# A change to a kernel

A Trainium2 kernel in Tile for eight cores. Each change is traced through the code before it is run; then its result is given, and at the end why.

## The inputs

From the reference program:

~~~python
D_MODEL = 2048
BATCH = 1
SEQ = 512
DEPTH = 1
ATTN_HEADS = 8
ATTN_QK_DIM = 64
ATTN_V_DIM = 2 * ATTN_QK_DIM
ATTN_QK_WIDTH = ATTN_HEADS * 2 * ATTN_QK_DIM
ATTN_WIDTH = ATTN_HEADS * ATTN_V_DIM
Q_BLOCK = 128
MLSTM_HEADS = 4
MLSTM_QK_DIM = 128
MLSTM_V_DIM = 256
MLSTM_QK_WIDTH = MLSTM_HEADS * MLSTM_QK_DIM
MLSTM_WIDTH = MLSTM_HEADS * MLSTM_V_DIM
CONV_WIDTH = 4
CHUNK = 64
N_MEM = 256
CROSS_HEADS = 4
CROSS_HEAD_DIM = 128
CROSS_WIDTH = CROSS_HEADS * CROSS_HEAD_DIM
D_FF = 4 * D_MODEL
EPS = 1e-6
IN_WIDTHS = (ATTN_QK_WIDTH, ATTN_QK_WIDTH, ATTN_WIDTH, 2 * MLSTM_QK_WIDTH, MLSTM_WIDTH, MLSTM_WIDTH, MLSTM_HEADS, MLSTM_HEADS, D_MODEL, D_MODEL)
IN_WIDTH = sum(IN_WIDTHS)
kernel_name = "hybrid_diffattn_mlstm_gated_block"
_drawn_inputs = setup_float32
def setup_float32(seed: int = 0) -> dict:
    key = jax.random.key(0)
    ks = iter(jax.random.split(key, 40))
    f32 = jnp.float32
    def normal(shape, scale):
        return jax.random.normal(next(ks), shape, f32) * scale
    def gain(shape):
        return 1.0 + normal(shape, 0.02)
    L = DEPTH
    return {
        "x": normal((BATCH, SEQ, D_MODEL), 1.0),
        "mem": normal((BATCH, N_MEM, D_MODEL), 1.0),
        "norm_mix": gain((L, D_MODEL)),
        "w_in": normal((L, D_MODEL, IN_WIDTH), D_MODEL ** -0.5),
        "b_igate": normal((L, MLSTM_HEADS), 0.1),
        "b_fgate": jnp.broadcast_to(jnp.linspace(3.0, 6.0, MLSTM_HEADS, dtype=f32), (L, MLSTM_HEADS)) + normal((L, MLSTM_HEADS), 0.1),
        "conv_w": normal((L, CONV_WIDTH, 2 * MLSTM_QK_WIDTH), CONV_WIDTH ** -0.5),
        "conv_b": normal((L, 2 * MLSTM_QK_WIDTH), 0.02),
        "lam_q1": normal((L, ATTN_QK_DIM), 0.1),
        "lam_k1": normal((L, ATTN_QK_DIM), 0.1),
        "lam_q2": normal((L, ATTN_QK_DIM), 0.1),
        "lam_k2": normal((L, ATTN_QK_DIM), 0.1),
        "attn_norm": gain((L, ATTN_V_DIM)),
        "mlstm_norm": gain((L, MLSTM_WIDTH)),
        "w_attn_br": normal((L, ATTN_WIDTH, D_MODEL), ATTN_WIDTH ** -0.5),
        "w_mlstm_br": normal((L, MLSTM_WIDTH, D_MODEL), MLSTM_WIDTH ** -0.5),
        "w_out": normal((L, D_MODEL, D_MODEL), D_MODEL ** -0.5),
        "norm_cross": gain((L, D_MODEL)),
        "norm_mem": gain((L, D_MODEL)),
        "w_cq": normal((L, D_MODEL, CROSS_WIDTH), D_MODEL ** -0.5),
        "w_ckv": normal((L, D_MODEL, 2 * CROSS_WIDTH), D_MODEL ** -0.5),
        "w_co": normal((L, CROSS_WIDTH, D_MODEL), CROSS_WIDTH ** -0.5),
        "norm_mlp": gain((L, D_MODEL)),
        "w_up": normal((L, D_MODEL, D_FF), D_MODEL ** -0.5),
        "w_down": normal((L, D_FF, D_MODEL), D_FF ** -0.5),
        "norm_final": gain((D_MODEL,)),
    }
def setup_float32(seed=0):
    import zlib
    import numpy as np
    out = dict(_drawn_inputs(seed))
    spreads = {}
    factors = {'norm_mix': 3.127,
     'b_igate': 64.0,
     'conv_b': 8.0,
     'lam_k1': 8.0,
     'lam_q2': 8.0,
     'attn_norm': 7.312,
     'mlstm_norm': 8.0,
     'norm_cross': 8.0,
     'norm_mem': 8.0,
     'norm_mlp': 9.848,
     'norm_final': 7.45}
    for name, (base, spread) in spreads.items():
        noise = np.random.default_rng([zlib.crc32(name.encode()), seed]).standard_normal(out[name].shape)
        drawn = base * np.exp(spread * noise) if base else spread * noise
        out[name] = __import__('jax').numpy.asarray(drawn.astype(out[name].dtype))
    for name, factor in factors.items():
        out[name] = (out[name] * factor).astype(out[name].dtype)
    return out
def setup_inputs():
    return {k: jnp.asarray(v).astype(jnp.bfloat16) for k, v in setup_float32(0).items()}
~~~

## The kernel

This version passes the check below. Parts that the changes do not touch are left out, as marked.

~~~python
from contextlib import ExitStack, contextmanager
import numpy as np
import concourse.bass as bass
import concourse.tile as tile
from concourse import mybir
F = mybir.ActivationFunctionType
A = mybir.AluOpType
AX = mybir.AxisListType
BF = mybir.dt.bfloat16
FH = mybir.dt.float16
F32 = mybir.dt.float32
D, S, NK = 2048, 512, 16
# ... lines 13 to 47 left out
def kernel(tc, ins, outs):
    nc = tc.nc
    V, T, SC, P, SY = nc.vector, nc.tensor, nc.scalar, nc.gpsimd, nc.sync
    out = outs[0]
    nbt, mmt = _tables()
    nb_d = nc.inline_tensor(nbt, name="negbias_tab")
    mm_d = nc.inline_tensor(mmt, name="mmask_tab")
# ... lines 55 to 86 stand in the diff
            if not hit:
                break
            o = max(q[1] for q in hit)
        o = (o + 31) // 32 * 32
        placed.append((o, o + b, t0, t1))
        OFF[nm] = (o, b)
    PLAN_END = max(q[1] for q in placed)
    with ExitStack() as es:
        tpid = T.partition_id()
        cst = es.enter_context(tc.sbuf_pool(name="cst", bufs=1))
        big = es.enter_context(tc.sbuf_pool(name="big", bufs=1))
        pp = es.enter_context(tc.psum_pool(name="pp", bufs=1))
        PB = {"acc": 2, "sp": 2, "ml": 2, "wt": 1, "po": 1}
        cnt = {}
        def pt_(tag, shape=(128, 512), dt=F32):
            return pp.tile(list(shape), dt, name=tag, tag=tag, bufs=PB[tag])
        def acc(shape=(128, 512), dt=F32):
            return pt_("acc", shape, dt)
        def ct(shape, dt=F32, name="c"):
            return cst.tile(list(shape), dt, name=name)
        def sb(name, shape, dt, slot=None):
            return big.tile(list(shape), dt, name=name, offset=OFF[slot or name][0])
# ... lines 109 to 112 left out
        def fs():
            return rot("fs", 4, [128, 520], F32)
        def ld(t, src):
            return SY.dma_start(out=t, in_=src)
# ... lines 117 to 119 left out
        def ldk(t, src, n):
            st = t.shape[1] // n
            for q in range(n):
                ld(t[:, q * st:(q + 1) * st, :], src[:, q * st:(q + 1) * st, :])
        xr = sb("xr", [128, 4, D], BF)
# ... lines 125 to 128 left out
        SC.dma_start(out=xr[:, :, 0:512], in_=xv[:, :, 0:512])
        for i, nm in enumerate(("norm_mix", "norm_mem")):
            ld(g4[16 * i:16 * i + 16, :], ins[nm][0].rearrange("(k p) -> k p", p=128))
        SC.dma_start(out=xr[:, :, 512:1024], in_=xv[:, :, 512:1024])
        ld(xr[:, :, 1024:1536], xv[:, :, 1024:1536])
        SC.dma_start(out=xr[:, :, 1536:2048], in_=xv[:, :, 1536:2048])
        wmqk = sb("wmqk", [128, NK, 128], BF)
        wv1 = sb("wv1", [128, NK, 136], BF)
        waq = sb("waq", [128, NK, 128], BF)
        wak = sb("wak", [128, NK, 128], BF)
        wv2 = sb("wv2", [128, NK, 256], BF)
        negb = sb("negb", [128, 512], F32)
# ... lines 141 to 143 left out
        lamv = sb("lamv", [128, 4, 64], BF)
        mmask = sb("mmask", [128, 128], F32)
# ... lines 146 to 172 left out
        wga = sb("wga", [128, NK, 256], BF)
        ldk(wga, wslice(O_GA, 256), 8)
        wgm = sb("wgm", [128, NK, 256], BF)
        ldk(wgm, wslice(O_GM, 256), 8)
        xo = sb("xo", [128, 4, 256], BF)
        ld(xo[:], ins["x"][0, :, bass.ds(pid * 256, 256)].rearrange("(t p) f -> p t f", p=128))
        mbuf = sb("memb", [128, 4, D], BF)
# ... lines 180 to 184 left out
        wckv = sb("wckv", [128, NK, 128], BF)
        ldk(wckv, ins["w_ckv"][0].rearrange("(k p) n -> p k n", p=128), 4)
        wab = sb("wab", [128, 8, 256], BF)
        ldk(wab, ins["w_attn_br"][0].rearrange("(k p) n -> p k n", p=128), 2)
        wmb = sb("wmb", [128, 8, 256], BF)
        ldk(wmb, ins["w_mlstm_br"][0].rearrange("(k p) n -> p k n", p=128), 2)
        wout = sb("wout", [128, NK, 256], BF)
        ldk(wout, ins["w_out"][0].rearrange("(k p) n -> p k n", p=128), 8)
        wcq = sb("wcq", [128, 2, 512], BF)
# ... lines 194 to 202 left out
        onesf = sb("onesf", [128, 128], F32)
        V.memset(onesf[:], 1.0)
        mhalf = ct([128, 8], F32, "mhalf")
# ... lines 206 to 227 left out
        xT = sb("xT", [128, NK, 512], FH)
# ... lines 229 to 231 left out
        SC.activation(out=warm[:], in_=mhalf[:, 0:1], func=F.Copy)
        def squares(q):
            for t in range(4):
                src = xr[:, t, q * 512:(q + 1) * 512]
# ... lines 236 to 263 left out
        Rx = sb("Rx", [128, 512], F32)
# ... lines 265 to 271 left out
        tri = sb("tri", [128, 128], F32)
        lt = sb("lt", [128, 2, 64], F32)
# ... lines 274 to 281 left out
        class Plan:
# ... lines 283 to 285 left out
            def add(self, prio, gen, ready=0.0):
                t = {"g": gen, "r": ready, "p": prio, "q": None}
                self._next(t)
                self.th.append(t)
# ... lines 290 to 293 left out
            def sig(self, key, delay=0.0):
                self.ev[key] = self.end + self.lag + delay
            def rel(self, tag):
                self.slots[tag].append(self.end + self.lag)
            def run_until(self, keys):
                while not keys or not all(k in self.ev for k in keys):
                    for t in self.th:
                        while t["q"] is not None and t["q"][0] == "W" and t["q"][1] in self.ev:
                            t["r"] = max(t["r"], self.ev[t["q"][1]])
                            self._next(t)
                    self.th = [t for t in self.th if t["q"] is not None]
                    c = []
                    for n, t in enumerate(self.th):
                        kind, what = t["q"][:2]
                        if kind == "E":
                            c.append((max(t["r"], self.free[what]), 1, t["p"], n, t))
                        elif kind == "A" and self.slots[what]:
                            c.append((max(t["r"], min(self.slots[what])), 0, t["p"], n, t))
                    if not c:
                        assert not keys and not self.th, (keys, [(t["p"], t["q"]) for t in self.th])
                        break
                    s0, kind, _, _, t0 = min(c)
                    if kind == 0:
                        tag = t0["q"][1]
                        self.slots[tag].remove(min(self.slots[tag]))
                        t0["r"] = s0
                        self._next(t0)
                        continue
                    e = t0["q"][1]
# ... lines 323 to 335 stand in the diff
        def W(key):
            return ("W", key)
        def Q(tag):
            return ("A", tag)
        def PE(c):
            return ("E", "PE", c)
        def mm(n, cnt=1):
            return PE(cnt * max(0.03, n * 0.000513))
        def DV(n, k=0.00104):
            return ("E", "DVE", 0.07 + n * k)
# ... lines 346 to 353 stand in the diff
        @contextmanager
        def exchange(dests):
            with tc.collective(replica_groups=G8, shared_outs=[d[:] for d in dests], sems=len(dests)) as cc:
                for d, s in zip(dests, cc.sems):
                    sem_of[id(d)] = s
                def send(dst, src, pat=AG, kind="repeat"):
                    sm = sem_of[id(dst)]
                    inc = cc.remote_dma_broadcast_einops(dst[:], src, remote_sem=sm, **{kind: pat})
                    cc.wait_inc(sm, inc, acquire=[dst[:]])
                yield send
        def gemm_g(ps, wt, c0, n0=0, n=512):
            for k0 in range(0, NK, 4):
                yield mm(n, 4)
                for k in range(k0, k0 + 4):
                    T.matmul(ps[:], lhsT=wt[:, k, c0:c0 + 128], rhs=xT[:, k, n0:n0 + n], start=(k == 0), stop=(k == NK - 1))
        def gemm_t(ps, wt, t, n):
            for k0 in range(0, NK, 4):
                yield mm(n, 4)
                for k in range(k0, k0 + 4):
                    T.matmul(ps[:], lhsT=xT[:, k, t * 128:(t + 1) * 128], rhs=wt[:, k, :], start=(k == 0), stop=(k == NK - 1))
        def bcast_g(cols, n, pb):
            yield PE(0.27 * n)
            for t in range(n):
                T.matmul(pb[:, t * 128:(t + 1) * 128], lhsT=cols[:, t:t + 1].to_broadcast([128, 128]), rhs=identf[:], start=True, stop=True)
        qkA = sb("qkA", [128, 8, 512], FH)
        attA = sb("attA", [128, 8, 512], FH)
        hmA = sb("hmA", [128, 8, 512], FH)
        ssA = ct([128, 8, 4], F32, "ssA")
        vm1 = sb("vm1", [128, 4, 129], FH)
        gz = ct([128, 4, 8], F32, "gz")
        va = sb("va", [128, 4, 128], FH)
        tho = sb("tho", [128, 4, 128], FH)
        qT = sb("qT", [128, 512], FH)
        kT = sb("kT", [128, 512], FH)
        Mx = sb("Mx", [128, 512], F32)
        acol = ct([128, 4], F32, "acol")
        Em = ct([128, 4], F32, "Em")
        hf = sb("hf", [128, 4, 128], FH)
        attf = sb("attf", [128, 512], F32)
        sqa = sb("sqa", [128, 512], BF)
        xoT = ct([128, 2, 512], BF, "xoT")
        tgs, yA, s1A, cqA, coA, x2A = {}, {}, {}, {}, {}, {}
# ... lines 396 to 436 left out
        def conv_g():
            yield Q("acc")
            ps = acc()
            yield W("x")
            yield from gemm_g(ps, wmqk, 0)
            sig("mqk_gemm")
            yield W("Rx")
# ... lines 444 to 447 left out
            V.tensor_mul(u[:, 3:515], ps[:], Rx[:])
            rel("acc")
            yield Q("ml")
            pcv = pt_("ml")
            yield mm(512, 4)
            for j in range(4):
                T.matmul(pcv[:], lhsT=cds[j][:], rhs=u[:, j:j + 512], start=(j == 0), stop=(j == 3))
            th = fs()[:].bitcast(FH)[:, 0:512]
            yield AC(512)
            SC.activation(out=th, in_=pcv[:], func=F.Tanh, scale=0.5, bias=hcb[:])
            yield DV(128)
            V.tensor_scalar_add(out=th, in0=th, scalar1=1.0)
            mqk = sb("mqk", [128, 512], FH)
            yield DV(570)
            V.scalar_tensor_tensor(out=mqk[:], in0=pcv[:], scalar=cols[:, 0:1], in1=th, op0=A.add, op1=A.mult)
# ... lines 463 to 469 stand in the diff
            for t in range(4):
                yield Q("sp")
                pv = pt_("sp", (128, 136))
                yield from gemm_t(pv, wv1, t, 136)
                S_.fork(0.5, v1e_g(t, pv))
            for t in range(4):
# ... lines 476 to 481 left out
            yield AC(1900)
            SC.activation(out=la[:], in_=gif[:, 1, :], func=F.Abs)
            SC.activation(out=la[:], in_=la[:], func=F.Exp, scale=-1.0)
            SC.activation(out=la[:], in_=la[:], func=F.Ln, bias=1.0)
# ... lines 486 to 490 left out
            V.tensor_tensor_scan(out=lx[:, 1:4], data0=onesf[:, 0:3], data1=lf[:, 0:3], initial=0.0, op0=A.mult, op1=A.add)
# ... lines 492 to 533 left out
        def mE_g():
            yield W("Mx")
            for t in range(4):
# ... lines 537 to 541 left out
                ee = rot("ee", 4, [128, 512], F32)
# ... lines 543 to 549 left out
        def mlstm_g():
            yield W("qk")
            pts = []
            for t in range(4):
# ... lines 554 to 561 left out
                pt = rot("pt", 4, [128, 512], FH)
# ... lines 563 to 565 left out
                pts.append(pt)
            yield W("vm1")
            yield W("Em")
            yield Q("ml")
            yield Q("ml")
            pn = [pt_("ml", (128, 2, 129)) for _ in range(2)]
            yield mm(129, 10)
            for jt in range(4):
                for t in range(jt + 1):
                    T.matmul(pn[jt // 2][:, jt % 2, :], lhsT=pts[t][:, (jt - t) * 128:(jt - t + 1) * 128], rhs=vm1[:, t, :], start=(t == 0), stop=(t == jt))
            rden = ct([128, 4], F32, "rden")
            yield AC(60)
            for h in range(2):
                SC.activation(out=rden[:, 2 * h:2 * h + 2].unsqueeze(2), in_=pn[h][:, :, 128:129], func=F.Abs)
            yield DV(190)
            V.tensor_max(rden[:], rden[:], Em[:])
            V.reciprocal(rden[:], rden[:])
            ssm = ct([128, 4], F32, "ssm")
            yield AC(1400)
            for jt in range(4):
                jm = rot("jm", 2, [128, 128], F32)
# ... lines 587 to 593 stand in the diff
            rel("ml")
            rel("ml")
            sig("hf")
        def hm_g():
            yield W("hf")
            for t in range(4):
                yield W(f"tho{t}")
            hg = sb("hg", [128, 4, 128], FH)
            yield DV(512)
            V.scalar_tensor_tensor(out=hg[:], in0=tho[:], scalar=1.0, in1=hf[:], op0=A.add, op1=A.mult)
            yield W("ss")
            ssp = ct([128, 4], F32, "ssp")
            yield DV(20)
            V.tensor_reduce(out=ssp[:], in_=ssA[:, bass.ds((vpid // 2) * 2, 2), :].rearrange("p a b -> p b a"), axis=AX.X, op=A.add)
            rm = yield from rsq_g(ssp[:], 4, 1.0 / 256, "rm")
            yield Q("ml")
            tp = pt_("ml", (128, 512), FH)
            for jt in range(4):
                yield DV(30)
                V.tensor_scalar_mul(out=hg[:, jt, :], in0=hg[:, jt, :], scalar1=rm[:, jt:jt + 1])
            yield mm(128, 4)
            for jt in range(4):
                T.transpose(tp[:, 128 * jt:128 * jt + 128], hg[:, jt, :], identh[:])
            hmT = sb("hmT", [128, 512], FH)
            yield DV(330)
            V.tensor_scalar_mul(out=hmT[:], in0=tp[:], scalar1=gml[:])
# ... lines 620 to 626 stand in the diff
                yield W(f"a{key}go")
                yield Q("acc")
                ps = acc()
                yield from gemm_g(ps, wt, 0)
                S_.fork(0.5, aqke_g(ps, key))
        def aqke_g(ps, key):
            yield W("Rx")
            yield DV(512)
            if key == "q":
                V.scalar_tensor_tensor(out=qT[:], in0=ps[:], scalar=-0.125, in1=Rx[:], op0=A.mult, op1=A.mult)
            else:
                V.tensor_mul(kT[:], ps[:], Rx[:])
            rel("acc")
            sig(key)
        def v2_g():
            yield W("v2go")
            for t in range(4):
                tag = ("acc", "po")[t % 2]
                yield Q(tag)
                pv = pt_(tag, (128, 256))
                yield from gemm_t(pv, wv2, t, 256)
# ... lines 648 to 659 left out
        def attS_g(i, m):
# ... lines 661 to 665 left out
                sp = pt_("sp")
# ... lines 667 to 678 left out
                dd = rot("dd", 4, [128, 128], FH)
# ... lines 680 to 689 left out
        def attW_g():
# ... lines 691 to 710 left out
            po = pt_("po")
            yield mm(128, 10)
            for i in range(4):
                for b in range(i + 1):
                    T.matmul(po[:, 128 * i:128 * i + 128], lhsT=va[:, b, :], rhs=wTs[i][:, b * 128:(b + 1) * 128], start=(b == 0), stop=(b == i))
            yield AC(512)
            SC.activation(out=sqa[:], in_=po[:], func=F.Square)
            S_.fork(1, attf_g(po))
            yield Q("sp")
            pss = pt_("sp", (128, 4))
            yield PE(0.1)
            for t in range(4):
                T.matmul(pss[:, t:t + 1], lhsT=sqa[:, 128 * t:128 * t + 128], rhs=onesb[:, 0:1], start=True, stop=True)
            ra = yield from rsq_g(pss[:], 4, 1.0 / 128, "ra")
            rel("sp")
            yield Q("sp")
            pb = pt_("sp")
            yield from bcast_g(ra, 4, pb)
            attT = sb("attT", [128, 512], FH)
            yield W("attf")
            yield DV(560)
            V.scalar_tensor_tensor(out=attT[:], in0=pb[:], scalar=gat[:], in1=attf[:], op0=A.mult, op1=A.mult)
# ... lines 733 to 739 stand in the diff
            rel("po")
            sig("attf")
        mss = ct([128, 2, 2], F32, "mss")
        def memsq_g():
            yield W("memgo")
            for t in range(2):
                for q in range(2):
                    jmm = sb("jmm", [128, 1024], BF)
                    yield AC(1000)
                    SC.activation(out=jmm[:], in_=memr[:, t, 1024 * q:1024 * q + 1024], func=F.Square, accum_out=mss[:, t, q:q + 1])
            ms2 = ct([128, 2], F32, "ms2")
            yield DV(10)
            V.tensor_reduce(out=ms2[:], in_=mss[:], axis=AX.X, op=A.add)
            rmem = yield from rsq_g(ms2[:], 2, 1.0 / D, "rmem")
            yield Q("wt")
            pbm = pt_("wt", (128, 256))
            yield from bcast_g(rmem, 2, pbm)
            Rm = sb("Rm", [128, 256], F32)
            yield DV(256)
            V.tensor_copy(Rm[:], pbm[:])
            rel("wt")
            for k in range(NK):
                yield W(f"mt{k}")
            yield W("ckvgo")
            yield Q("po")
            pc = pt_("po", (128, 256))
            for k0 in range(0, NK, 4):
                yield mm(256, 4)
                for k in range(k0, k0 + 4):
                    T.matmul(pc[:], lhsT=wckv[:, k, :], rhs=memT[:, k, :], start=(k == 0), stop=(k == NK - 1))
            ck = sb("ck", [128, 256], FH)
            yield DV(256)
            V.tensor_mul(ck[:], pc[:], Rm[:])
            rel("po")
# ... lines 774 to 780 stand in the diff
                yield Q("ml")
                tp = pt_("ml", (128, 256), BF)
                yield mm(128, 2)
                for t in range(2):
                    T.transpose(tp[:, t * 128:(t + 1) * 128], memr[:, t, k * 128:(k + 1) * 128], identb[:])
                if par:
                    yield DV(190)
                    V.tensor_scalar_mul(out=memT[:, k, :], in0=tp[:], scalar1=gT[:, 16 + k:17 + k])
                else:
                    yield AC(280)
                    SC.activation(out=memT[:, k, :], in_=tp[:], func=F.Copy, scale=gT[:, 16 + k:17 + k])
                rel("ml")
                sig(f"mt{k}")
        wcqh = wcq[:].bitcast(FH)
        def xo_g():
            yield W("xogo")
            for j in range(2):
                yield Q("ml")
                tp = pt_("ml", (128, 512), BF)
                yield mm(128, 4)
                for t in range(4):
                    T.transpose(tp[:, t * 128:(t + 1) * 128], xo[:, t, j * 128:(j + 1) * 128], identb[:])
# ... lines 803 to 811 left out
        cv = [None]
        def cv_g():
            yield W("ck")
            cv[0] = sb("cv", [128, 2, 4, 128], FH)
# ... lines 816 to 825 left out
        def gates_g(h):
            yield W(f"g{h}go")
            for gi, wt in enumerate((wga, wgm)):
                for j in range(2):
                    yield Q("acc")
                    ps = acc((128, 256))
# ... lines 832 to 836 left out
        def gatee_g(ps, h, gi, j):
            zg = rot("zg", 2, [128, 256], F32)
# ... lines 839 to 841 left out
            tg = sb(f"tg{4 * h + 2 * gi + j}", [128, 256], FH)
# ... lines 843 to 846 left out
        def y_g(h):
# ... lines 848 to 853 left out
            ya = sb(f"ya{h}", [128, 2, 256], F32)
            for j in range(2):
                yield Q("acc")
                ps = acc((128, 256))
                for k0 in (0, 4):
                    yield mm(256, 4)
                    for k in range(k0, k0 + 4):
                        T.matmul(ps[:], lhsT=wab[:, k, 128 * j:128 * j + 128], rhs=attA[:, k, hs], start=(k == 0), stop=(k == 7))
                yield DV(256)
                V.scalar_tensor_tensor(out=ya[:, j, :], in0=tgs[h, 0, j][:], scalar=1.0, in1=ps[:], op0=A.add, op1=A.mult)
                rel("acc")
            yield W("hm")
            for j in range(2):
                yield Q("acc")
                ps = acc((128, 256))
                for k0 in (0, 4):
                    yield mm(256, 4)
                    for k in range(k0, k0 + 4):
                        T.matmul(ps[:], lhsT=wmb[:, k, 128 * j:128 * j + 128], rhs=hmA[:, k, hs], start=(k == 0), stop=(k == 7))
                ym = sb(f"ym{h}{j}", [128, 256], F32)
                yield DV(256)
                V.scalar_tensor_tensor(out=ym[:], in0=tgs[h, 1, j][:], scalar=1.0, in1=ps[:], op0=A.add, op1=A.mult)
                rel("acc")
                yb = sb(f"yb{h}{j}", [128, 256], FH)
                yield DV(256)
# ... lines 879 to 885 stand in the diff
            yield W("xo")
            yield Q("acc")
            yield Q("acc")
            po = [acc((128, 256)), acc((128, 256))]
            for jj in range(2):
                yield W(f"y{h}{jj}")
                for j in range(2):
                    for k0 in (0, 4):
                        yield mm(256, 4)
                        for k in range(k0, k0 + 4):
                            T.matmul(po[j][:], lhsT=wout[:, 2 * k + jj, 128 * j:128 * j + 128], rhs=yA[h, jj][:, k, :], start=(jj == 0 and k == 0), stop=(jj == 1 and k == 7))
            x1b = sb(f"x1b{h}", [128, 2, 256], FH)
            sq1 = sb(f"sq1{h}", [128, 2, 256], BF)
            for j in range(2):
                yield DV(256)
                V.scalar_tensor_tensor(out=x1b[:, j, :], in0=po[j][:], scalar=0.5, in1=xoT[:, j, hs], op0=A.mult, op1=A.add)
            sig(f"x1b{h}")
            aw[h, "x1b"] = x1b
            for j in range(2):
                yield AC(256)
                SC.activation(out=sq1[:, j, :], in_=x1b[:, j, :], func=F.Square)
            yield Q("ml")
            pss = pt_("ml", (128, 256))
            yield mm(256, 2)
            for j in range(2):
                T.matmul(pss[:], lhsT=onesb[:], rhs=sq1[:, j, :], start=(j == 0), stop=(j == 1))
            s1s = sb(f"s1s{h}", [128, 8, 32], F32)
            yield AC(256)
            SC.activation(out=s1s[:].rearrange("p a b -> p (a b)"), in_=pss[:], func=F.Copy)
# ... lines 915 to 921 stand in the diff
            rel("acc")
            rel("acc")
            sig(f"x1{h}")
        def cq_g(h):
            yield W(f"x1b{h}")
            x1b = aw[h, "x1b"]
            cqS = sb(f"cqS{h}", [128, 8, 4, 32], FH)
            for g in range(2):
                yield Q("sp")
                pqs = pt_("sp", (128, 2, 256))
                yield mm(256, 4)
                for a in range(2):
                    for j in range(2):
                        T.matmul(pqs[:, a, :], lhsT=wcqh[:, j, 128 * (2 * g + a):128 * (2 * g + a) + 128], rhs=x1b[:, j, :], start=(j == 0), stop=(j == 1))
                yield AC(256)
                SC.activation(out=cqS[:, :, 2 * g, :], in_=pqs[:, 0, :].rearrange("p (s t) -> p s t", s=8), func=F.Copy)
                yield DV(256)
                V.tensor_copy(cqS[:, :, 2 * g + 1, :], pqs[:, 1, :].rearrange("p (s t) -> p s t", s=8))
# ... lines 940 to 946 stand in the diff
            yield DV(256)
            V.tensor_reduce(out=s1t[:], in_=s1A[h][:].rearrange("p r t -> p t r"), axis=AX.X, op=A.add)
            yield Q("sp")
            psr = pt_("sp", (128, 1))
            yield PE(0.1)
            for d in range(4):
                T.matmul(psr[32 * d:32 * d + 32, :], lhsT=s1t[0:1, :], rhs=identf[0:1, 0:1], start=True, stop=True, skip_group_check=True, tile_position=(0, 32 * d))
            rc = yield from rsq_g(psr[:], 1, 1.0 / D, f"rc{h}")
            rel("sp")
# ... lines 956 to 960 left out
        def cross_g(h):
            yield W(f"cq{h}")
            yield Q("ml")
            pq = pt_("ml", (128, 128))
            yield mm(128, 8)
            for r in range(8):
                T.matmul(pq[:], lhsT=identh[:], rhs=cqA[h][:, r, :], start=(r == 0), stop=(r == 7))
            cqT = sb(f"cqT{h}", [128, 128], FH)
# ... lines 969 to 985 left out
            cp = sb(f"cp{h}", [128, 256], FH)
# ... lines 987 to 991 left out
            cd = sb(f"cd{h}", [128, 128], FH)
            yield DV(200)
            V.reciprocal(cr[:], cl[:])
            V.tensor_scalar_mul(out=cd[:], in0=identh[:], scalar1=cr[:])
            yield Q("po")
            tp = pt_("po", (128, 2, 128))
            yield mm(128, 2)
            for mt in range(2):
                T.matmul(tp[:, mt, :], lhsT=cp[:, mt * 128:(mt + 1) * 128], rhs=cd[:], start=True, stop=True)
            cpT = sb(f"cpT{h}", [128, 2, 128], FH)
            yield DV(256)
            V.tensor_copy(cpT[:], tp[:])
            rel("po")
            yield W("cv")
            yield Q("ml")
            pco = pt_("ml", (128, 4, 32))
            yield PE(0.24)
            for g in range(4):
                for mt in range(2):
                    T.matmul(pco[:, g, :], lhsT=cv[0][:, mt, g, :], rhs=cpT[:, mt, 32 * g:32 * g + 32], start=(mt == 0), stop=(mt == 1), skip_group_check=True)
            co = sb(f"co{h}", [128, 128], FH)
            yield DV(128)
            V.tensor_copy(co[:], pco[:].rearrange("p a b -> p (a b)"))
# ... lines 1015 to 1021 stand in the diff
            yield W(f"x1{h}")
# ... lines 1023 to 1043 stand in the diff
        ubs = {}
        def up_g(h):
# ... lines 1046 to 1052 stand in the diff
                    yield W(f"x2{h}{jj}")
                    for k0 in (0, 4):
                        yield mm(256, 4)
                        for k in range(k0, k0 + 4):
                            T.matmul(ps[:], lhsT=wup[j // 4][:, 2 * k + jj, 128 * (j % 4):128 * (j % 4) + 128], rhs=x2A[h, jj][:, k, :], start=(jj == 0 and k == 0), stop=(jj == 1 and k == 7))
                if j == 7:
                    sig(f"up{h}")
                if j % 2 == 0:
                    ub = rot("ub", 4, [128, 2, 256], BF)
                S_.fork(0.5, upe_g(ps, ub, h, j))
        def upe_g(ps, ub, h, j):
            rl_ = rot("rl", 2, [128, 256], F32)
            yield DV(256)
            V.tensor_relu(rl_[:], ps[:])
            rel("acc")
            yield AC(256)
            SC.activation(out=ub[:, j % 2, :], in_=rl_[:], func=F.Square)
            if j % 2:
                ubs[h, j // 2] = ub
                sig(f"u{h}{j // 2}")
        def usend_g():
            yield W("Cc")
            for h in range(2):
                for q in range(4):
# ... lines 1077 to 1083 stand in the diff
            yield W("sq20")
            yield W("sq21")
            yield Q("ml")
            pss = pt_("ml", (128, 4))
            yield PE(0.2)
            for t in range(4):
                for j in range(2):
                    T.matmul(pss[:, t:t + 1], lhsT=sq2[:, j, 128 * t:128 * t + 128], rhs=onesb[:, 0:1], start=(j == 0), stop=(j == 1), skip_group_check=True)
            s2 = ct([128, 4], F32, "s2")
            yield DV(4)
            V.tensor_copy(s2[:], pss[:])
# ... lines 1095 to 1101 stand in the diff
                tp = pt_("ml", (128, 256))
                yield PE(0.5)
                for j in range(2):
                    T.transpose(tp[:, j * 128:(j + 1) * 128], x1[:, j, t * 128:(t + 1) * 128], identf[:])
                yield DV(256)
                V.tensor_copy(x2t[:, t, :], tp[:])
# ... lines 1108 to 1110 left out
            V.tensor_reduce(out=s2t[:], in_=s2A[:].rearrange("p a b -> p b a"), axis=AX.X, op=A.add)
            V.tensor_scalar(out=r2[:], in0=s2t[:], scalar1=1.0 / D, scalar2=EPS, op0=A.mult, op1=A.add)
            V.reciprocal(r2[:], r2[:])
        for key, at in (("par1", 20.0), ("par2", 26.0), ("par3", 36.0), ("v1go", 25.5), ("aqgo", 29.0), ("akgo", 32.0), ("v2go", 38.0), ("g1go", 45.5), ("xogo", 56.0), ("memgo", 56.0),
                        ("ckvgo", 52.5), ("wcqgo", 62.5), ("wabgo", 54.0), ("wmbgo", 55.6), ("woutgo", 61.6), ("y1go", 0.0)):
            S_.ev[key] = at
        with exchange([qkA, ssA, attA, hmA]) as send:
# ... lines 1118 to 1128 left out
            S_.add(4, aqk_g())
            S_.add(5, v2_g())
            S_.add(11.5, xo_g())
            S_.add(11, memT_g(0))
            S_.add(11, memT_g(1))
            S_.add(10, memsq_g())
            S_.add(12, gates_g(0))
# ... lines 1136 to 1144 stand in the diff
            for j in range(2):
                yA[h, j] = sb(f"yA{h}{j}", [128, 8, 256], FH)
            s1A[h] = sb(f"s1A{h}", [128, 8, 32], F32)
            cqA[h] = sb(f"cqA{h}", [128, 8, 128], FH)
            coA[h] = sb(f"coA{h}", [128, 8, 128], FH)
            x2A[0, h] = sb(f"x2A0{h}", [128, 8, 256], BF)
            dests += [yA[h, 0], yA[h, 1], s1A[h], cqA[h], coA[h], x2A[0, h]]
        x1 = sb("x1", [128, 2, 512], F32)
        sq2 = sb("sq2", [128, 2, 512], BF)
        with exchange(dests) as send:
            snd[1] = send
            sig("Cb")
            for h in range(2):
                S_.add(3 + h, y_g(h))
                S_.add(2 + 2 * h, wout_g(h))
                S_.add(2 + 2 * h, cq_g(h))
                S_.add(1 + 2 * h, rc_g(h))
                S_.add(1 + 2 * h, cross_g(h))
# ... lines 1163 to 1171 stand in the diff
            x2A[1, j] = sb(f"x2A1{j}", [128, 8, 256], BF)
        s2A = ct([128, 8, 4], F32, "s2A")
        uA = {(h, q): sb(f"uA{h}{q}", [128, 8, 512], BF) for h in range(2) for q in range(4)}
# ... lines 1175 to 1188 stand in the diff
            for t in range(4):
                ps = pt_("wt" if t % 2 else "po", (128, 256))
# ... lines 1191 to 1197 stand in the diff
                j3 = rot("j3", 2, [128, 256], F32)
                SC.activation(out=j3[:], in_=x3[:], func=F.Square, accum_out=pk[:, 128:129])
                V.tensor_mul(pk[:, 0:128].bitcast(BF), x3[:], gfin[:])
                send(fA[t], pk[:])
                sf = ct([128, 1], F32, f"sf{t}")
                V.tensor_reduce(out=sf[:], in_=fA[t][:, :, 128:129].rearrange("p a b -> p b a"), axis=AX.X, op=A.add)
                rf = rsq(sf[:], 1, 1.0 / D, f"rf{t}")
                ob = rot("ob", 2, [128, 8, 256], BF)
                ov = out[0, t * 128:(t + 1) * 128, :].rearrange("p (r f) -> p r f", r=8)
                for q in range(2):
                    V.tensor_scalar_mul(out=ob[:, 4 * q:4 * q + 4, :], in0=fA[t][:, 4 * q:4 * q + 4, 0:128].bitcast(BF), scalar1=rf[:])
                    SY.dma_start(out=ov[:, 4 * q:4 * q + 4, :], in_=ob[:, 4 * q:4 * q + 4, :])
~~~

## The check

Each version is built for the chip and then run in the instruction-level simulator with its race detector on. The run must end, and the outputs must be finite and agree with the reference within bounds. A version can fail by a data race, a semaphore race, a deadlock, NaN or inf, wrong values, a read of memory that it has not written, or a refusal by the build. The simulator fills memory that was never written with NaN and refuses most reads of bytes that still belong to an earlier tile. Tile gives a tile its slot at its first write; tiles of one tag take their slots in the order in which the code first writes them, while other ready work may be reordered; a deadlock over slots is found when the kernel is built.

## Change 1, to the kernel above

~~~diff
--- before.py
+++ after.py
@@ -55,32 +55,32 @@
     id_d = nc.inline_tensor(np.eye(128, dtype=np.float32), name="ident_tab")
     pid = SY.partition_id()
     vpid = V.partition_id()
-    TB = [("xr", 16384, 0, 27), ("wmqk", 4096, 0, 27), ("wv1", 4352, 0, 33), ("waq", 4096, 0, 37), ("wak", 4096, 0, 42), ("wv2", 8192, 0, 51),
-          *[(f"fs{i}", 2080, 0, 66) for i in range(4)], ("xT", 16384, 0, 75), ("Rx", 2048, 0, 75), ("negb", 2048, 0, 62),
-          ("mmask", 512, 0, 62), ("onesf", 512, 0, 62), ("tri", 512, 0, 62), ("lamv", 512, 0, 40), ("lt", 512, 0, 40), *[(f"cd4{i}", 256, 0, 40) for i in range(4)],
-          ("u", 1056, 0, 40), ("mqk", 1024, 0, 45), ("qkA", 8192, 0, 54), ("va", 1024, 0, 62), ("vm1", 1056, 0, 62), ("tho", 1024, 0, 62),
-          ("Mx", 2048, 30, 54), *[(f"Md{i}", 512, 30, 54) for i in range(2)], *[(f"pt{i}", 1024, 30, 54) for i in range(4)],
-          *[(f"ee{i}", 2048, 30, 54) for i in range(4)], *[(f"pe{i}", 1024, 30, 62) for i in range(4)],
-          *[(f"wT{i}", 1024, 30, 62) for i in range(4)], *[(f"dd{i}", 256, 30, 62) for i in range(4)], *[(f"jm{i}", 512, 30, 62) for i in range(2)],
-          *[(n, 1024, 30, 62) for n in ("hg", "hf", "hmT", "sqa", "attT")], ("attf", 2048, 30, 62),
-          ("qT", 1024, 0, 62), ("kT", 1024, 0, 62), ("attA", 8192, 0, 84), ("hmA", 8192, 0, 84),
-          ("wga", 8192, 0, 75), ("wgm", 8192, 0, 75), *[(f"tg{i}", 512, 47, 86) for i in range(8)], *[(f"zg{i}", 1024, 47, 75) for i in range(2)],
-          ("wab", 4096, 28, 86), ("wmb", 4096, 28, 86), ("wout", 8192, 28, 97), ("wcq", 2048, 28, 97), ("xo", 2048, 28, 60),
-          ("memb", 16384, 28, 66), ("wckv", 4096, 28, 66), ("jmm", 2048, 28, 66), ("Rm", 1024, 28, 66), ("ck", 512, 28, 70),
-          ("ckA", 4096, 55, 106), ("cv", 2048, 60, 106), ("yA00", 4096, 55, 82), ("yA01", 4096, 55, 82), ("yA10", 4096, 55, 96), ("yA11", 4096, 55, 96),
-          *[(f"{n}{h}", b, 55, 110) for n, b in (("s1A", 1024), ("cqA", 2048), ("coA", 2048)) for h in range(2)],
-          *[(f"ya{h}", 2048, 58, 90) for h in range(2)], *[(f"ym{h}{j}", 1024, 58, 90) for h in range(2) for j in range(2)],
-          *[(f"yb{h}{j}", 512, 58, 95) for h in range(2) for j in range(2)], ("x1", 4096, 67, 130),
-          *[(f"{n}{h}", b, 67, 106) for n, b in (("x1b", 1024), ("sq1", 1024), ("cqS", 2048), ("s1s", 1024), ("s1t", 128), ("cqT", 256), ("cp", 512), ("cpT", 512), ("co", 256), ("cd", 256)) for h in range(2)],
-          ("sq2", 2048, 85, 140), *[(f"x2b{h}{j}", 512, 85, 116) for h in range(2) for j in range(2)],
-          *[(f"x2A0{j}", 4096, 55, 175) for j in range(2)], *[(f"x2A1{j}", 4096, 96, 175) for j in range(2)],
-          ("wup0", 16384, 67, 175), ("wup1", 16384, 76, 175), ("wdn", 32768, 107, 300),
-          *[(f"uA{h}{q}", 8192, 96, 300) for h in range(2) for q in range(4)], *[(f"fA{t}", 4128, 176, 300) for t in range(4)],
-          *[(f"rl{i}", 1024, 96, 300) for i in range(2)], *[(f"ub{i}", 1024, 96, 300) for i in range(4)], ("x2t", 4096, 140, 300),
-          *[(f"x3{i}", 1024, 140, 300) for i in range(2)], *[(f"pk{i}", 544, 140, 300) for i in range(2)], *[(f"j3{i}", 1024, 140, 300) for i in range(2)],
-          *[(f"ob{i}", 4096, 180, 300) for i in range(2)]]
+    TB = [("xr", 16384, 0, 26), ("wmqk", 4096, 0, 26), ("wv1", 4352, 0, 35), ("waq", 4096, 0, 37), ("wak", 4096, 0, 43), ("wv2", 8192, 0, 58),
+          *[(f"fs{i}", 2080, 0, 57) for i in range(4)], ("xT", 16384, 0, 95), ("Rx", 2048, 0, 96), ("negb", 2048, 0, 55),
+          ("mmask", 512, 0, 49), ("onesf", 512, 0, 45), ("tri", 512, 0, 40), ("lamv", 512, 0, 40), ("lt", 512, 0, 40), *[(f"cd4{i}", 256, 0, 33) for i in range(4)],
+          ("u", 1056, 0, 33), ("mqk", 1024, 0, 39), ("qkA", 8192, 0, 51), ("va", 1024, 0, 62), ("vm1", 1056, 0, 53), ("tho", 1024, 0, 60),
+          ("Mx", 2048, 30, 50), *[(f"Md{i}", 512, 30, 50) for i in range(2)], *[(f"pt{i}", 1024, 30, 53) for i in range(4)],
+          *[(f"ee{i}", 2048, 30, 52) for i in range(4)], *[(f"pe{i}", 1024, 30, 59) for i in range(4)],
+          *[(f"wT{i}", 1024, 30, 62) for i in range(4)], *[(f"dd{i}", 256, 30, 59) for i in range(4)], *[(f"jm{i}", 512, 30, 55) for i in range(2)],
+          ("hg", 1024, 40, 65), ("hf", 1024, 40, 61), ("hmT", 1024, 40, 69), ("sqa", 1024, 40, 64), ("attT", 1024, 40, 72), ("attf", 2048, 40, 68),
+          ("qT", 1024, 0, 54), ("kT", 1024, 0, 54), ("attA", 8192, 0, 98), ("hmA", 8192, 0, 102),
+          ("wga", 8192, 0, 84), ("wgm", 8192, 0, 95), *[(f"tg{i}", 512, 58, 102) for i in range(8)], *[(f"zg{i}", 1024, 58, 96) for i in range(2)],
+          ("wab", 4096, 28, 98), ("wmb", 4096, 28, 102), ("wout", 8192, 28, 109), ("wcq", 2048, 28, 111), ("xo", 2048, 28, 80),
+          ("memb", 16384, 28, 78), ("wckv", 4096, 28, 78), ("jmm", 2048, 50, 65), ("Rm", 1024, 60, 79), ("ck", 512, 70, 82),
+          ("ckA", 4096, 68, 115), ("cv", 2048, 78, 118), ("yA00", 4096, 68, 88), ("yA01", 4096, 68, 91), ("yA10", 4096, 68, 107), ("yA11", 4096, 68, 110),
+          ("s1A0", 1024, 68, 95), ("s1A1", 1024, 68, 114), ("cqA0", 2048, 68, 98), ("cqA1", 2048, 68, 116), ("coA0", 2048, 68, 114), ("coA1", 2048, 68, 128),
+          *[(f"ya{h}", 2048, 70, 103) for h in range(2)], *[(f"ym{h}{j}", 1024, 70, 103) for h in range(2) for j in range(2)],
+          *[(f"yb{h}{j}", 512, 70, 106) for h in range(2) for j in range(2)], ("x1", 4096, 85, 175),
+          *[(f"{n}{h}", b, 85, 120) for n, b in (("x1b", 1024), ("sq1", 1024), ("cqS", 2048), ("s1s", 1024), ("s1t", 128), ("cqT", 256), ("cp", 512), ("cpT", 512), ("co", 256), ("cd", 256)) for h in range(2)],
+          ("sq2", 2048, 95, 130), *[(f"x2b{h}{j}", 512, 95, 140) for h in range(2) for j in range(2)],
+          *[(f"x2A0{j}", 4096, 68, 135) for j in range(2)], *[(f"x2A1{j}", 4096, 110, 160) for j in range(2)],
+          ("wup0", 16384, 62, 150), ("wup1", 16384, 66, 160), ("wdn0", 8192, 82, 300), ("wdn1", 8192, 90, 300), ("wdn2", 8192, 100, 300), ("wdn3", 8192, 105, 300),
+          *[(f"uA{h}{q}", 8192, 112, 300) for h in range(2) for q in range(4)], *[(f"fA{t}", 4128, 161, 300) for t in range(4)],
+          *[(f"rl{i}", 1024, 100, 160) for i in range(2)], *[(f"ub{i}", 1024, 100, 163) for i in range(4)], ("x2t", 4096, 150, 300),
+          *[(f"x3{i}", 1024, 161, 300) for i in range(2)], *[(f"pk{i}", 544, 161, 300) for i in range(2)], *[(f"j3{i}", 1024, 161, 300) for i in range(2)],
+          *[(f"ob{i}", 4096, 165, 300) for i in range(2)]]
     OFF, placed = {}, []
-    for nm, b, t0, t1 in sorted(TB, key=lambda e: (e[1] < 500, -e[3], -e[1])):
+    for nm, b, t0, t1 in sorted(TB, key=lambda e: (e[1] < 2000, -e[3], -e[1])):
         o = 0
         while True:
             hit = [q for q in placed if q[2] < t1 and t0 < q[3] and q[0] < o + b and o < q[1]]
@@ -323,13 +323,13 @@
                     s0, _, _, _, t0 = min((x for x in c if x[1] and x[4]["q"][1] == e and x[0] <= s0 + 0.2), key=lambda x: (x[2], x[0], x[3]))
                     self.end = s0 + t0["q"][2]
                     self.free[e] = self.end
-                    lag = {"PE": 0.25, "DVE": 0.13, "ACT": 0.2, "POOL": 0.15}[e]
+                    lag = {"PE": 0.25, "DVE": 0.13, "ACT": 0.2, "POOL": 0.15, "DMA": 0.0}[e]
                     t0["r"] = self.end
                     self.lag = lag
                     self._next(t0)
                     if t0["q"] is not None and (t0["q"][0] != "E" or t0["q"][1] != e or e != "PE"):
                         t0["r"] += lag
-        S_ = Plan({"PE": 22.0, "DVE": 27.0, "ACT": 25.0, "POOL": 22.0})
+        S_ = Plan({"PE": 22.0, "DVE": 27.0, "ACT": 25.0, "POOL": 22.0, "DMA": 0.0})
         S_.slots = {"acc": [0.0] * 2, "sp": [0.0] * 2, "ml": [0.0] * 2, "wt": [0.0], "po": [0.0], "pd": [0.0] * 4, "ya": [0.0]}
         S_.ev = {"rx": 27.0, "Rx": 29.0, "x": 22.0}
         sig, rel = S_.sig, S_.rel
@@ -346,8 +346,10 @@
         def AC(n):
             return ("E", "ACT", 0.1 + n * 0.0009)
         PO, PW = ("E", "POOL", 0.1), ("E", "POOL", 1.0)
-        def X(mb, q=1.5):
-            return 0.9 + mb * 2.9 + q
+        def xsig(key, mb, q=1.6):
+            at = max(S_.free["DMA"], S_.end + 0.9)
+            S_.free["DMA"] = at + 2.91 * mb
+            S_.ev[key] = at + 2.91 * mb + q
         AG = "R p f -> S p R f"
         A2A = "R p S f -> S p R f"
         sem_of = {}
@@ -463,7 +465,7 @@
             rel("ml")
             yield PO
             snd[0](qkA, mqk[:])
-            sig("qk", X(1, 5))
+            xsig("qk", 1, 3)
         def v1_g():
             yield W("mqk_gemm")
             yield W("v1go")
@@ -587,7 +589,7 @@
                 SC.activation(out=jm[:], in_=pn[jt // 2][:, jt % 2, 0:128], func=F.Square, scale=rden[:, jt:jt + 1], accum_out=ssm[:, jt:jt + 1])
             yield PO
             snd[0](ssA, ssm[:])
-            sig("ss", X(0.02, 4))
+            xsig("ss", 0.02, 3.5)
             yield DV(800)
             for jt in range(4):
                 V.tensor_scalar_mul(out=hf[:, jt, :], in0=pn[jt // 2][:, jt % 2, 0:128], scalar1=rden[:, jt:jt + 1])
@@ -620,7 +622,7 @@
             rel("ml")
             yield PO
             snd[0](hmA, hmT[:])
-            sig("hm", X(1, 2))
+            xsig("hm", 1)
         def aqk_g():
             yield W("mqk_gemm")
             for wt, dst, key in ((waq, qT, "q"), (wak, kT, "k")):
@@ -733,7 +735,7 @@
             rel("sp")
             yield PO
             snd[0](attA, attT[:])
-            sig("att", X(1, 2))
+            xsig("att", 1)
         def attf_g(po):
             yield DV(512)
             V.tensor_copy(attf[:], po[:])
@@ -774,7 +776,7 @@
             yield W("Cb")
             yield PO
             snd[1](ckA, ck[:])
-            sig("ck", X(0.5, 2))
+            xsig("ck", 0.5)
         def memT_g(par):
             yield W("memgo")
             for k in range(par, NK, 2):
@@ -879,7 +881,7 @@
                 V.tensor_add(yb[:], ym[:], ya[:, j, :])
                 yield PO
                 snd[1](yA[h, j], yb[:])
-                sig(f"y{h}{j}", X(0.5))
+                xsig(f"y{h}{j}", 0.5)
         def wout_g(h):
             hs = slice(256 * h, 256 * h + 256)
             yield W(f"y{h}0")
@@ -915,7 +917,7 @@
             rel("ml")
             yield PO
             snd[1](s1A[h], s1s[:], A2A, "rearrange")
-            sig(f"s1{h}", X(0.1))
+            xsig(f"s1{h}", 0.13)
             for j in range(2):
                 yield DV(256)
                 V.scalar_tensor_tensor(out=x1[:, j, hs], in0=po[j][:], scalar=0.5, in1=xoT[:, j, hs], op0=A.mult, op1=A.add)
@@ -940,7 +942,7 @@
                 rel("sp")
             yield PO
             snd[1](cqA[h], cqS[:].rearrange("p s h t -> p s (h t)"), A2A, "rearrange")
-            sig(f"cq{h}", X(0.25))
+            xsig(f"cq{h}", 0.25)
         def rc_g(h):
             yield W(f"s1{h}")
             s1t = sb(f"s1t{h}", [128, 32], F32)
@@ -1015,7 +1017,7 @@
             rel("ml")
             yield PO
             snd[1](coA[h], co[:])
-            sig(f"co{h}", X(0.25))
+            xsig(f"co{h}", 0.25)
         def wco_g(h):
             hs = slice(256 * h, 256 * h + 256)
             yield W(f"co{h}")
@@ -1023,21 +1025,21 @@
             if h:
                 yield W("Cc")
             for j in range(2):
-                yield Q("acc")
-                ps = acc((128, 256))
+                yield Q("sp")
+                ps = pt_("sp", (128, 256))
                 yield mm(256, 4)
                 for g in range(4):
                     T.matmul(ps[:].rearrange("p (r t) -> p r t", r=8), lhsT=wco[:, g, 128 * j:128 * j + 128],
                              rhs=coA[h][:].rearrange("p r (h t) -> p r h t", h=4)[:, :, g, :], start=(g == 0), stop=(g == 3))
                 yield DV(256)
                 V.tensor_add(x1[:, j, hs], ps[:], x1[:, j, hs])
-                rel("acc")
+                rel("sp")
                 x2b = sb(f"x2b{h}{j}", [128, 256], BF)
                 yield AC(300)
                 SC.activation(out=x2b[:], in_=x1[:, j, hs], func=F.Copy, scale=gmlp[:, j:j + 1])
                 yield PO
                 snd[1 + h](x2A[h, j], x2b[:])
-                sig(f"x2{h}{j}", X(0.5))
+                xsig(f"x2{h}{j}", 0.5)
                 yield AC(256)
                 SC.activation(out=sq2[:, j, hs], in_=x1[:, j, hs], func=F.Square)
             sig(f"sq2{h}")
@@ -1046,7 +1048,10 @@
             yield W(f"x2{h}0")
             if h:
                 yield W("up0")
+            yield W("wup0")
             for j in range(8):
+                if j == 4:
+                    yield W("wup1")
                 yield Q("acc")
                 ps = acc((128, 256))
                 for jj in range(2):
@@ -1077,7 +1082,7 @@
                     yield W(f"u{h}{q}")
                     yield PO
                     snd[2](uA[h, q], ubs[h, q][:].rearrange("p a b -> p (a b)"))
-                    sig(f"uA{h}{q}", X(1))
+                    xsig(f"uA{h}{q}", 1)
         r2 = ct([128, 4], F32, "r2")
         x2t = sb("x2t", [128, 4, 256], F32)
         def s2_g():
@@ -1095,7 +1100,7 @@
             rel("ml")
             yield PO
             snd[2](s2A, s2[:])
-            sig("s2", X(0.02, 5))
+            xsig("s2", 0.02)
             yield W("up1")
             for t in range(4):
                 yield Q("ml")
@@ -1136,9 +1141,30 @@
             S_.run_until(("att", "hm"))
         wup = [None, None]
         wuv = ins["w_up"][0].rearrange("(k p) n -> p k n", p=128)
-        def ld_wup(q):
-            wup[q] = sb(f"wup{q}", [128, NK, 512], BF)
-            ldk(wup[q], wuv[:, :, 512 * q:512 * q + 512], 16)
+        wdv = ins["w_down"][0].rearrange("(k p) n -> p k n", p=128)
+        wdn = [None] * 4
+        gate = ct([128, 1], F32, "gate")
+        dep = mybir.DependencyInfo(mybir.DependencyClass.Sync, mybir.DependencyReason.DATA)
+        def wl_g(mk, st, src, n, c):
+            t = mk()
+            for q in range(n):
+                yield ("E", "DMA", c)
+                yield AC(1)
+                at = SC.activation(out=gate[:], in_=mhalf[:, 0:1], func=F.Copy)
+                d = ld(t[:, q * st:(q + 1) * st, :], src[:, q * st:(q + 1) * st, :])
+                tc.add_manual_dep(d.ins, at.ins.name, dep, reason="paced load")
+        def mk_w(lst, i, name, k, n):
+            def mk():
+                lst[i] = sb(name, [128, k, n], BF)
+                return lst[i]
+            return mk
+        def wls_g():
+            for q in range(2):
+                yield from wl_g(mk_w(wup, q, f"wup{q}", NK, 512), 1, wuv[:, :, 512 * q:512 * q + 512], NK, 0.37)
+                sig(f"wup{q}", 2.0)
+            for q in range(4):
+                yield W(("y10", "y11", "co0", "x200")[q])
+                yield from wl_g(mk_w(wdn, q, f"wdn{q}", 16, 256), 4, wdv[:, 16 * q:16 * q + 16, :], 4, 0.78)
         ckA = sb("ckA", [128, 8, 256], FH)
         dests = [ckA]
         for h in range(2):
@@ -1163,9 +1189,8 @@
             S_.add(1, wco_g(0))
             S_.add(11, cv_g())
             S_.add(12, gates_g(1))
+            S_.add(20, wls_g())
             S_.run_until(("g1", "y00"))
-            ld_wup(0)
-            ld_wup(1)
             S_.add(14, up_g(0))
             S_.run_until(("x201", "co1"))
         for j in range(2):
@@ -1175,14 +1200,10 @@
         with exchange([x2A[1, 0], x2A[1, 1], s2A, *uA.values()]) as send:
             snd[2] = send
             sig("Cc", 1.0)
-            wdn = sb("wdn", [128, 64, 256], BF)
-            wdv = ins["w_down"][0].rearrange("(k p) n -> p k n", p=128)
             S_.add(2, wco_g(1))
             S_.add(3, usend_g())
             S_.add(5, s2_g())
             S_.add(15, up_g(1))
-            S_.run_until(("x210", "x211"))
-            ldk(wdn, wdv, 16)
             S_.run_until(())
         fA = [sb(f"fA{t}", [128, 8, 129], F32) for t in range(4)]
         with exchange(fA) as send:
@@ -1191,7 +1212,7 @@
                 o = 128 * (t % 2)
                 for j in range(8):
                     for r in range(8):
-                        T.matmul(ps[:], lhsT=uA[t // 2, j // 2][:, r, 256 * (j % 2) + o:256 * (j % 2) + o + 128], rhs=wdn[:, 8 * r + j, :], start=(j == 0 and r == 0), stop=(j == 7 and r == 7))
+                        T.matmul(ps[:], lhsT=uA[t // 2, j // 2][:, r, 256 * (j % 2) + o:256 * (j % 2) + o + 128], rhs=wdn[r // 2][:, 8 * (r % 2) + j, :], start=(j == 0 and r == 0), stop=(j == 7 and r == 7))
                 x3 = rot("x3", 2, [128, 256], F32)
                 V.scalar_tensor_tensor(out=x3[:], in0=ps[:], scalar=r2[:, t:t + 1], in1=x2t[:, t, :], op0=A.mult, op1=A.add)
                 pk = rot("pk", 2, [128, 129], F32)
~~~

### Trace

1. Hunks in order.
   - TB: new lifetimes; `wdn` becomes `wdn0`..`wdn3` (8192 bytes each); the sort threshold goes from 500 to 2000. Touches SBUF offsets only.
   - `Plan`: a "DMA" entry in the lag table and in `free`.
   - `X` is replaced by `xsig`, and each send's `sig(..., X(..))` by `xsig`.
   - `wco_g`: PSUM tag "acc" becomes "sp".
   - `up_g`: waits on "wup0" and, at `j == 4`, "wup1".
   - `ld_wup` becomes `wl_g`/`mk_w`/`wls_g`, with tile `gate` and a manual dependency.
   - Exchange 2 gains `S_.add(20, wls_g())` and loses the two `ld_wup` calls.
   - Exchange 3 loses the `wdn` load and one `run_until`.
   - The final matmul reads `wdn[r // 2]`.

2. TB space. Could the build run out? Only tiles live together add up. At t=112..114:
   - `uA` 65536, `wup` 32768, `wdn` 32768: 131072.
   - four `x2A`, 16384: 147456. `x1` 4096: 151552.
   - the `x1b`..`cd` group, 7040 per h: 165632.
   - `sq2` 2048, `x2b` 2048, `rl` 2048, `ub` 4096: 175872.
   - `ckA` 4096, `cv` 2048, `s1A1` 1024, `cqA1` 2048, both `coA` 4096: 189184.

   The Trainium skill's SBUF page gives about 208 KiB usable. That leaves about 23600 for first-fit gaps and for `cst`, whose full contents are left out. Visible `cst` tiles such as `xoT` (2048) are small. t=30 comes to about 167900 and t=82 to about 167900. No overflow is shown, though gaps cannot be excluded.

3. Names. Does every `sb` name exist in the table? `mk_w` makes `wup0`, `wup1`, `wdn0`..`wdn3`, all present. `hg`, `hf`, `hmT`, `sqa`, `attT`, `attf` are listed singly, as are `s1A0`..`coA1`. Nothing printed still asks for `wdn` alone. This closes.

4. Lifetimes against code order. A new tile on an old tile's bytes must wait for the old readers; a cycle would need the old reader to wait on the new tile.
   - `wab`, `wout`, `memb` start at 28, so they can share only with `xr` and `wmqk` (end 26), the two that ended at 27 before. Same candidate set.
   - `hg`..`attf` start at 40 and can take `wv1`, `waq`, `u`, `mqk`, `cd4`. Their readers run in the conv, v1 and q stages, ahead of attention and the mLSTM output. None of those readers needs `hg`..`attf`.
   - `wup0` starts at 62: it can take `va` and `wT` (62), `hf` (61), `tho` (60). `attW_g` and `hm_g` read them before "att" and "hm", and `S_.run_until(("att", "hm"))` precedes `wls_g`.
   - `wup1` starts at 66: it can take `jmm` (65). `memsq_g` has "memgo" 56.0 and is four ACT passes of about 1 µs. `wup1` follows 16 paced pieces of `wup0`, at 0.37 µs each or more, after the "att"/"hm" transfers. `memsq_g` comes first in the plan.

5. Exchange 2 destinations start at 68, sharing with `attf` (68), `hg` (65), `hf`, `jmm`. A remote core writes them, so must local reads be over? `attf` is read by the `attT` instruction before "att" and `hg` by the transposes before "hm", both before the exchange opens. `shared_outs` hands the tiles to the collective, and no new destination type appears. Send sources `hmT` (69) and `attT` (72) outlast 68, so they share nothing with the destinations.

6. Exchange 3. `uA` starts at 112 and can share with `coA0`? No, that ends at 114. With `wout` (109), `wcq` (111), `yA11` (110)? Yes. Their last readers are `wout_g(1)` and `cq_g(1)`, which feed "co1", and `S_.run_until(("x201", "co1"))` precedes the exchange. `coA1` (128) is read by `wco_g(1)` inside exchange 3 and outlives 112, so no sharing. `x2t` (150) may share with `sq2` or `wup0`; `s2_g` reads `sq2` before it writes `x2t`, and `W("up1")` follows the last `wup` matmul. `fA` starts at 161, after `wup1` and `x2A1` (160), and is written only after `run_until(())`.

7. `Plan` with "DMA". `c.append((max(t["r"], self.free[what]), ...` finds "DMA" in `free`, and the lag lookup finds 0.0. `xsig` writes `S_.ev[key]`, so `W` and `run_until` see it as before. Every printed send has its `xsig`: qk, ss, hm, att, ck, y, s1, cq, x2, co, uA, s2. The definition of `X` is gone and no printed line calls it.

8. `wco_g` on "sp". The bank budget stays 2+2+2+1+1 = 8. Could slots deadlock? `wco_g` holds one sp tile and frees it after the `tensor_add`; `cq_g` holds one and frees it after its two copies; `rc_g` holds one across `rsq_g`, which asks for no printed slot. None holds one sp while asking for another. Shape (128, 256) F32 is 1 KiB, inside a 2 KiB bank, and `rel("sp")` matches `Q("sp")`.

9. `wls_g`, first trip: `mk()` sets `wup[0]`, one DMA slot passes, ACT copies `mhalf[:, 0:1]` to `gate`, and SY loads `t[:, 0:1, :]`. Trip 8 loads row block 8, trip 15 row block 15, giving 16 of 16. After it `sig("wup0", 2.0)`. Is `wup[0]` still None when `up_g` indexes it? `yield W("wup0")` precedes j=0, and j=4 first waits on "wup1". Every byte has a printed writer before the read.

10. `wdn`: q waits on "y10", "y11", "co0", "x200". The first three come from exchange 2; "x200" is sent by `wco_g(0)`, also in exchange 2. No event needs `wdn`, so there is no cycle. Four trips of 4 rows give `[128, 16, 256]`. The final read `wdn[r // 2][:, 8 * (r % 2) + j, :]`: r=0, j=0 is row 0; r=3, j=5 is tile 1 row 13, global 29 = 8*3+5; r=7, j=7 is tile 3 row 15, global 63. All match `8 * r + j`. `S_.run_until(())` drains the thread first.

11. `wdn` slots. `wdn0` (82) may share with `memb`, `ck` (82), `xo` (80); `ck` was sent before any cross work. `wdn1` (90) may share with `wga` (84) and `yA00` (88); "g1" is reached before exchange 2 goes far, and the `wout_g(0)` reads do not depend on `wdn1`. `wdn2` follows "co0" and `wdn3` follows "x200", which are later than the `wab` and `hmA` reads of `y_g(1)`, since y10 and y11 come earlier in the same thread. Does `x1b` (85) on `wga` bytes stall `wout_g(0)`, which holds both acc slots? It would if `gates_g(1)` still needed an acc for its `wga` matmuls, but `wga` is the first weight of that loop, so likely they come earlier.

12. The paced load. `tc.add_manual_dep(d.ins, at.ins.name, dep, ...)` makes an edge between the load and the ACT copy just before it. Read as the load waiting on the copy, it points backwards in code, and by data it closes no cycle: the copy reads only `mhalf` and writes `gate`, which nobody reads. The class is `Sync`, so a semaphore carries it. Both operands are one fp32 column in SBUF, legal for ACT. A reversed edge would make the copy wait on a load whose slot needs old readers; the text "paced load" fits the first reading. The builder's handling is not printed.

13. Weighing. No printed line produces a wrong index, missing writer, slot cycle or overflow. The riskiest new access is `up_g` reading `wup[j // 4]` loaded by a scheduled thread; `yield W("wup0")` and `yield W("wup1")` close it. What remains is a lifetime set too short in TB, which would show as a deadlock over bytes, or first-fit gaps exceeding the space. The forecast is a pass.

Verdict before the run: it passes the check (chance of passing: 72 in 100).

### Result

The version passed the check.

## Why change 1 passed

A near version deadlocked:

~~~text
concourse.bass_interp.DeadlockException: Deadlock detected!
Tile ml_2127 (needed by I-2128, InstMatmult from kernel.py::1110) is waiting for a slot of tag 'ml' (without tag= or offset=, a tile's tag is its name) of pool 'pp' (bufs=2); all of that tag's slots are held by ml_2115, ml_2123.
Tile x2t_414 (needed by I-2120, InstTensorCopy from kernel.py::1112) is waiting for a slot of tag 'offset=114816 bytes=4096 bufs=1 align_bytes=32' of pool 'big' (bufs=1); live tiles on the bytes of that tag's free slots: x1_1052.
[cut]
~~~

From that version to this one:

~~~diff
--- before.py
+++ after.py
@@ -71,5 +71,5 @@
           ("s1A0", 1024, 68, 95), ("s1A1", 1024, 68, 114), ("cqA0", 2048, 68, 98), ("cqA1", 2048, 68, 116), ("coA0", 2048, 68, 114), ("coA1", 2048, 68, 128),
           *[(f"ya{h}", 2048, 70, 103) for h in range(2)], *[(f"ym{h}{j}", 1024, 70, 103) for h in range(2) for j in range(2)],
-          *[(f"yb{h}{j}", 512, 70, 106) for h in range(2) for j in range(2)], ("x1", 4096, 85, 160),
+          *[(f"yb{h}{j}", 512, 70, 106) for h in range(2) for j in range(2)], ("x1", 4096, 85, 175),
           *[(f"{n}{h}", b, 85, 120) for n, b in (("x1b", 1024), ("sq1", 1024), ("cqS", 2048), ("s1s", 1024), ("s1t", 128), ("cqT", 256), ("cp", 512), ("cpT", 512), ("co", 256), ("cd", 256)) for h in range(2)],
           ("sq2", 2048, 95, 130), *[(f"x2b{h}{j}", 512, 95, 140) for h in range(2) for j in range(2)],
@@ -77,5 +77,5 @@
           ("wup0", 16384, 62, 150), ("wup1", 16384, 66, 160), ("wdn0", 8192, 82, 300), ("wdn1", 8192, 90, 300), ("wdn2", 8192, 100, 300), ("wdn3", 8192, 105, 300),
           *[(f"uA{h}{q}", 8192, 112, 300) for h in range(2) for q in range(4)], *[(f"fA{t}", 4128, 161, 300) for t in range(4)],
-          *[(f"rl{i}", 1024, 100, 160) for i in range(2)], *[(f"ub{i}", 1024, 100, 163) for i in range(4)], ("x2t", 4096, 161, 300),
+          *[(f"rl{i}", 1024, 100, 160) for i in range(2)], *[(f"ub{i}", 1024, 100, 163) for i in range(4)], ("x2t", 4096, 150, 300),
           *[(f"x3{i}", 1024, 161, 300) for i in range(2)], *[(f"pk{i}", 544, 161, 300) for i in range(2)], *[(f"j3{i}", 1024, 161, 300) for i in range(2)],
           *[(f"ob{i}", 4096, 165, 300) for i in range(2)]]
~~~

The weakest place is `s2_g`. For each t it transposes `x1[:, j, t * 128:(t + 1) * 128]` into an `ml` tile, then runs `V.tensor_copy(x2t[:, t, :], tp[:])`. So `x2t` is first written at t=0, while t=1 to 3 still have to read `x1`.

The deciding rule is in the code: the planner separates two names only if `q[2] < t1 and t0 < q[3]`. The passing version has `("x1", 4096, 85, 175)` and `("x2t", 4096, 150, 300)`. 150 < 175 and 85 < 300, so first-fit must give them different bytes.

The near version ended `x1` at 160 and began `x2t` at 161, so sharing was allowed. The message shows it happened: `x2t_414`, needed by the copy I-2120, waits on bytes held by `x1_1052`. The matmul I-2128 waits for an `ml` slot while `ml_2115` and `ml_2123` hold both. Likely these are the tiles of t=0 and t=1, which free only through copies into `x2t`, and I-2128 belongs to t=2, a remaining reader of `x1`. That closes the cycle.

The old table (`x1` to 130, `x2t` from 140) also permitted sharing; only where first-fit happened to put them protected that passing kernel, and those offsets are not printed.

On a chip. No chip run of this version is shown, and a pass in the simulator leaves that open.

The trace in hindsight. The forecast was right, but the deciding pair was never tested. Step 6 lists `sq2` and `wup0` as neighbours of `x2t` and omits `x1`, the tile that `s2_g` reads throughout its loop. Step 13 names a lifetime set too short, showing as a deadlock over bytes, only as a leftover doubt.

Step 7 is false: "Every printed send has its `xsig`". `send(fA[t], pk[:])` has none; it runs after the plan is drained.

Step 2's sums recount correctly. Steps 8 (`rsq_g`), 11 (when `gates_g(1)` finishes) and 12 (the edge's direction) rest on left-out lines or a guess. The pass settles the doubts about space and slot cycles for this build.

To carry over. When a planner's hand-written lifetimes change, check each loop that writes one planned tile while still reading another: the two intervals must overlap, or the planner may give both the same bytes, and the loop can then deadlock when the later reads need slots that only those writes free.
